# Order of the two opening loads on the scalar queue, and the grouping of the final output stores for the second token half

A Trainium2 kernel in Tile, reviewed for correctness before it was run.

## The reference

~~~python
import jax, jax.numpy as jnp
from jax import lax
import numpy as np
D_MODEL = 2048
BATCH = 1
SEQ = 512
DEPTH = 2
HEAD_DIM = 128
N_HEADS_NA = 6
N_HEADS_DIL = 6
N_HEADS_MEM = 4
W_NA = N_HEADS_NA * HEAD_DIM
W_DIL = N_HEADS_DIL * HEAD_DIM
W_MEM = N_HEADS_MEM * HEAD_DIM
MIX_WIDTH = W_NA + W_DIL + W_MEM
IN_SPLITS = (W_NA,) * 4 + (W_DIL,) * 4 + (W_MEM,) * 2
IN_COLS = sum(IN_SPLITS)
N_MEM = 256
GRID_W = 64
NA_WIN_ROWS = 8
NA_WIN_COLS = 16
NA_QCOL_BLOCK = 16
NA_KCOL_BLOCK = 32
DIL_CONFIGS = ((128, 1), (512, 4), (2048, 16))
ROPE_THETA = 10000.0
EPS = 1e-6
NEG = -1e30
SCALE = HEAD_DIM ** -0.5
kernel_name = "hybrid_natten_dilated_memory_encoder"
def rms_norm(x, g):
    xf = x.astype(jnp.float32)
    y = xf * lax.rsqrt(jnp.mean(xf * xf, axis=-1, keepdims=True) + EPS)
    return (y * g.astype(jnp.float32)).astype(x.dtype)
def rope(x, pos):
    half = HEAD_DIM // 2
    inv = ROPE_THETA ** (-jnp.arange(half, dtype=jnp.float32) / half)
    ang = pos.astype(jnp.float32)[:, None] * inv[None, :]
    cos = jnp.cos(ang)[None, :, None, :]
    sin = jnp.sin(ang)[None, :, None, :]
    xf = x.astype(jnp.float32)
    x1, x2 = xf[..., :half], xf[..., half:]
    return jnp.concatenate([x1 * cos - x2 * sin, x2 * cos + x1 * sin], axis=-1).astype(x.dtype)
def neighbourhood_attention(q, k, v, rpb):
    B, T, H, hd = q.shape
    rows = T // GRID_W
    win_r = min(NA_WIN_ROWS, rows)
    n_cb = GRID_W // NA_QCOL_BLOCK
    def grid(a):
        return a.reshape(B, rows, GRID_W, H, hd).transpose(1, 0, 3, 2, 4)
    qg, kg, vg = grid(q), grid(k), grid(v)
    qcol = np.arange(GRID_W).reshape(n_cb, NA_QCOL_BLOCK)
    kstart = np.clip(np.arange(n_cb) * NA_QCOL_BLOCK - NA_WIN_COLS // 2, 0, GRID_W - NA_KCOL_BLOCK)
    kcol = kstart[:, None] + np.arange(NA_KCOL_BLOCK)[None, :]
    cstart = np.clip(qcol - NA_WIN_COLS // 2, 0, GRID_W - NA_WIN_COLS)
    col_ok = (kcol[:, None, :] >= cstart[:, :, None]) & (kcol[:, None, :] < cstart[:, :, None] + NA_WIN_COLS)
    dc_idx = np.clip(kcol[:, None, :] - qcol[:, :, None], -(NA_WIN_COLS - 1), NA_WIN_COLS - 1) + NA_WIN_COLS - 1
    rpb32 = rpb.astype(jnp.float32)
    def one_row(r):
        rs = jnp.clip(r - win_r // 2, 0, rows - win_r)
        k_rows = lax.dynamic_slice_in_dim(kg, rs, win_r, axis=0)
        v_rows = lax.dynamic_slice_in_dim(vg, rs, win_r, axis=0)
        k_blk = k_rows[:, :, :, kcol]
        v_blk = v_rows[:, :, :, kcol]
        q_blk = qg[r].reshape(B, H, n_cb, NA_QCOL_BLOCK, hd)
        s = jnp.einsum('bhcqd,wbhcjd->bhcqwj', q_blk, k_blk).astype(jnp.float32) * SCALE
        dr_idx = rs + jnp.arange(win_r) - r + NA_WIN_ROWS - 1
        bias = rpb32[:, dr_idx[None, None, :, None], dc_idx[:, :, None, :]]
        s = jnp.where(col_ok[:, :, None, :], s + bias[None], NEG)
        p = jax.nn.softmax(s.reshape(B, H, n_cb, NA_QCOL_BLOCK, win_r * NA_KCOL_BLOCK), axis=-1)
        p = p.reshape(s.shape).astype(v.dtype)
        o = jnp.einsum('bhcqwj,wbhcjd->bhcqd', p, v_blk)
        return o.reshape(B, H, GRID_W, hd)
    out = lax.map(one_row, jnp.arange(rows))
    return out.transpose(1, 0, 3, 2, 4).reshape(B, T, H, hd)
def banded_attention(q, k, v, half):
    lead = q.shape[:-2]
    L, hd = q.shape[-2], q.shape[-1]
    nb = -(-L // half)
    Lp = nb * half
    nl = len(lead)
    qb = jnp.pad(q, [(0, 0)] * nl + [(0, Lp - L), (0, 0)]).reshape(*lead, nb, half, hd)
    def key_blocks(a):
        c = jnp.pad(a, [(0, 0)] * nl + [(half, Lp - L + half), (0, 0)]).reshape(*lead, nb + 2, half, hd)
        return jnp.concatenate([c[..., :-2, :, :], c[..., 1:-1, :, :], c[..., 2:, :, :]], axis=-2)
    kb, vb = key_blocks(k), key_blocks(v)
    qpos = np.arange(Lp).reshape(nb, half)
    kpos = (np.arange(nb)[:, None] - 1) * half + np.arange(3 * half)[None, :]
    ok = (np.abs(kpos[:, None, :] - qpos[:, :, None]) <= half) & (kpos[:, None, :] >= 0) & (kpos[:, None, :] < L)
    s = jnp.einsum('...nqd,...nkd->...nqk', qb, kb).astype(jnp.float32) * SCALE
    s = jnp.where(ok, s, NEG)
    lse = jax.nn.logsumexp(s, axis=-1)
    p = jnp.exp(s - lse[..., None]).astype(v.dtype)
    o = jnp.einsum('...nqk,...nkd->...nqd', p, vb)
    return o.reshape(*lead, Lp, hd)[..., :L, :], lse.reshape(*lead, Lp)[..., :L]
def dilated_attention(q, k, v):
    B, T, H, hd = q.shape
    outs, lses = [], []
    for window, dil in DIL_CONFIGS:
        half = (window // 2) // dil
        L = T // dil
        def stream(a):
            return a.reshape(B, L, dil, H, hd).transpose(0, 2, 3, 1, 4)
        o, lse = banded_attention(stream(q), stream(k), stream(v), half)
        outs.append(o.transpose(0, 3, 1, 2, 4).reshape(B, T, H, hd))
        lses.append(lse.transpose(0, 3, 1, 2).reshape(B, T, H))
    w = jax.nn.softmax(jnp.stack(lses), axis=0)
    out = jnp.sum(w[..., None] * jnp.stack(outs).astype(jnp.float32), axis=0)
    return out.astype(q.dtype)
def memory_attention(q, mk, mv):
    s = jnp.einsum('bthd,bmhd->bhtm', q, mk).astype(jnp.float32) * SCALE
    p = jax.nn.softmax(s, axis=-1).astype(mv.dtype)
    return jnp.einsum('bhtm,bmhd->bthd', p, mv)
def setup_inputs(seed: int = 0) -> dict:
    key = jax.random.key(seed)
    ks = jax.random.split(key, 10)
    f32 = jnp.float32
    x = jax.random.normal(ks[0], (BATCH, SEQ, D_MODEL), f32)
    mem = jax.random.normal(ks[1], (BATCH, N_MEM, D_MODEL), f32)
    norm_g = 1.0 + 0.02 * jax.random.normal(ks[2], (DEPTH, D_MODEL), f32)
    w_in = jax.random.normal(ks[3], (DEPTH, D_MODEL, IN_COLS), f32) * D_MODEL ** -0.5
    na_rpb = 0.02 * jax.random.normal(ks[4], (DEPTH, N_HEADS_NA, 2 * NA_WIN_ROWS - 1, 2 * NA_WIN_COLS - 1), f32)
    mem_norm_g = 1.0 + 0.02 * jax.random.normal(ks[5], (D_MODEL,), f32)
    w_mem_kv = jax.random.normal(ks[6], (DEPTH, D_MODEL, 2 * W_MEM), f32) * D_MODEL ** -0.5
    w_out = jax.random.normal(ks[7], (DEPTH, MIX_WIDTH, D_MODEL), f32) * MIX_WIDTH ** -0.5
    final_g = 1.0 + 0.02 * jax.random.normal(ks[8], (D_MODEL,), f32)
    return {"x": x, "mem": mem, "norm_g": norm_g, "w_in": w_in, "na_rpb": na_rpb,
            "mem_norm_g": mem_norm_g, "w_mem_kv": w_mem_kv, "w_out": w_out, "final_g": final_g}
def reference(x, mem, norm_g, w_in, na_rpb, mem_norm_g, w_mem_kv, w_out, final_g):
    B, T, _ = x.shape
    pos = jnp.arange(T)
    offsets = np.cumsum(IN_SPLITS)[:-1].tolist()
    mem_n = rms_norm(mem, mem_norm_g)
    def heads(a, n):
        return a.reshape(a.shape[0], a.shape[1], n, HEAD_DIM)
    for l in range(DEPTH):
        h = rms_norm(x, norm_g[l])
        z = h @ w_in[l]
        na_q, na_k, na_v, na_g, dl_q, dl_k, dl_v, dl_g, m_q, m_g = jnp.split(z, offsets, axis=-1)
        o_na = neighbourhood_attention(heads(na_q, N_HEADS_NA), heads(na_k, N_HEADS_NA),
                                       heads(na_v, N_HEADS_NA), na_rpb[l]).reshape(B, T, W_NA)
        o_dl = dilated_attention(rope(heads(dl_q, N_HEADS_DIL), pos), rope(heads(dl_k, N_HEADS_DIL), pos),
                                 heads(dl_v, N_HEADS_DIL)).reshape(B, T, W_DIL)
        mk, mv = jnp.split(mem_n @ w_mem_kv[l], 2, axis=-1)
        o_m = memory_attention(heads(m_q, N_HEADS_MEM), heads(mk, N_HEADS_MEM),
                               heads(mv, N_HEADS_MEM)).reshape(B, T, W_MEM)
        y = jnp.concatenate([o_na * jax.nn.silu(na_g), o_dl * jax.nn.silu(dl_g), o_m * jax.nn.silu(m_g)], axis=-1)
        x = x + y @ w_out[l]
    return rms_norm(x, final_g)
_drawn_inputs = setup_inputs
def setup_inputs(seed=0):
    import zlib
    import numpy as np
    out = dict(_drawn_inputs(seed))
    spreads = {}
    factors = {'norm_g': 8.0, 'na_rpb': 8.0, 'mem_norm_g': 8.0, 'final_g': 2.864}
    for name, (base, spread) in spreads.items():
        noise = np.random.default_rng([zlib.crc32(name.encode()), seed]).standard_normal(out[name].shape)
        drawn = base * np.exp(spread * noise) if base else spread * noise
        out[name] = __import__('jax').numpy.asarray(drawn.astype(out[name].dtype))
    for name, factor in factors.items():
        out[name] = (out[name] * factor).astype(out[name].dtype)
    return out
~~~

## The kernel before

This version passed the check below.

~~~python
import math
from contextlib import ExitStack
import concourse.bass as bass
import concourse.tile as tile
from concourse import mybir
from concourse.masks import make_identity
from concourse._compat import with_exitstack
F32 = mybir.dt.float32
F32R = mybir.dt.float32r
I32 = mybir.dt.int32
BF16 = mybir.dt.bfloat16
AF = mybir.ActivationFunctionType
ALU = mybir.AluOpType
AX = mybir.AxisListType
PSUM = bass.MemoryType.PSUM
DRAM = bass.MemoryType.DRAM
P = 128
T = 512
D = 2048
KO = D // P
NL = 2
H_NA, H_DL, H_M = 6, 6, 4
NMEM = 256
SCALE = P ** -0.5
EPS = 1e-6
NEG = -1e30
ROWS = 8
W_HALF = 1024
W_BUFS = 4
AHEAD = 3
U_BUFS = 66
QK_PAIRS = 3
PAIRS = 4
TWO = {(s, h): QK_PAIRS for s, n in (("naq", 6), ("dlq", 6)) for h in range(n)}
TWO |= {("g", j): QK_PAIRS if j == 0 else PAIRS for j in range(0, 14, 2)}
PLAIN = 2
LAST = 2
WARM = 13
NA_TIMES = (7.0, 1.2, 3.0)
DIL_TIMES = (11.0, 1.3, 4.0)
MEM_TIMES = (4.0, 0.7, 3.5)
FIRST_LOADS = (0, 3, 2, 2, 2, 2, 2, 2)
SEQ = (
    [("v", 0)]
    + [("mv", 0)]
    + [("mk", h) for h in range(H_M)]
    + [("mq", h) for h in range(H_M)]
    + [(s, h) for h in range(4) for s in ("naq", "nak")]
    + [("v", 1)]
    + [(s, h) for h in range(4, 6) for s in ("naq", "nak")]
    + [(s, h) for h in range(2) for s in ("dlq", "dlk")]
    + [("v", 2)]
    + [(s, h) for h in range(2, 6) for s in ("dlq", "dlk")]
    + [("g", j) for j in range(16)]
    + [("o", j) for j in range(16)]
)
WPOS = {}
for _key in SEQ:
    WPOS[_key] = sum(4 if s in ("v", "mv") else 1 for s, _ in SEQ[:len(WPOS)])
MIX = [("m", h) for h in range(H_M)] + [("na", h) for h in range(H_NA)] + [("dl", h) for h in range(H_DL)]
NA_KB = [(0, 2), (0, 3), (1, 4), (2, 4)]
NA_COL = [0, 8, 24, 32]
NA_WIN = [128, 64, 64, 0]
NA_MASK = [0, 1, 1, 2]
NA_W = 256
@with_exitstack
def hybrid_kernel(ctx: ExitStack, tc: tile.TileContext, xT, memT, gains, rpbw, wts, cs_tab, dil_tab, na_tab, outT):
    nc = tc.nc
    cpool = ctx.enter_context(tc.tile_pool(name="cpool", bufs=1))
    sb = ctx.enter_context(tc.tile_pool(name="sb", bufs=2))
    ps = ctx.enter_context(tc.tile_pool(name="ps", bufs=1, space=PSUM))
    dpool = ctx.enter_context(tc.tile_pool(name="dpool", bufs=1, space=DRAM))
    uid = [0]
    def nm(s):
        uid[0] += 1
        return f"{s}_{uid[0]}"
    def f32t(tag, bufs, n=T):
        return sb.tile([P, n], F32, tag=tag, bufs=bufs, name=nm(tag))
    def f32rt(tag, bufs, n=T):
        return sb.tile([P, n], F32R, tag=tag, bufs=bufs, name=nm(tag))
    def u32():
        return f32t("u", U_BUFS)
    def u32r():
        return f32rt("u", U_BUFS)
    def tmp(n=T):
        return sb.tile([P, T], F32, tag="tmp", bufs=4, name=nm("tmp"))[:, :n]
    def x_tile(n):
        tag = ("p", "p", "p", "p", "pth", "pth", "ptl", "ptl")[n % 8]
        return f32t(tag, 4 if tag == "p" else 2)
    def acc_bank():
        return ps.tile([P, T], F32, tag="acc", bufs=4, name=nm("acc"))
    def sc_bank():
        return ps.tile([P, T], F32, tag="sc", bufs=3, name=nm("sc"))
    def stat():
        return sb.tile([P, 1], F32, tag="stat", bufs=24, name=nm("stat"))
    ones = cpool.tile([P, P], F32, tag="ones", name="ones")
    nc.gpsimd.memset(ones, 1.0)
    warm = cpool.tile([P, 1], F32, tag="warm", name="warm")
    eps = cpool.tile([P, 1], F32, tag="eps", name="eps")
    nc.gpsimd.memset(eps, EPS)
    x0 = x_tile(0)
    nc.scalar.dma_start(out=x0, in_=xT[0])
    g_sb = cpool.tile([P, 4 * KO], F32, tag="g_sb", name="g_sb")
    nc.scalar.dma_start(out=g_sb, in_=gains)
    ident = cpool.tile([P, P], F32, tag="ident", name="ident")
    make_identity(nc, ident)
    nc.scalar.activation(warm, ones[:, 0:1], AF.Exp)
    dil_sb = cpool.tile([P, 7 * P], F32, tag="dil_sb", name="dil_sb")
    rstd = cpool.tile([P, T], F32, tag="rstd", name="rstd")
    rstd_tok = cpool.tile([P, 4], F32, tag="rstd_tok", name="rstd_tok")
    rstd_m = cpool.tile([P, NMEM], F32, tag="rstd_m", name="rstd_m")
    rstd_mtok = cpool.tile([P, 2], F32, tag="rstd_mtok", name="rstd_mtok")
    ssq = cpool.tile([P, T], F32, tag="ssq", name="ssq")
    bank = sc_bank()
    for _ in range(WARM):
        nc.tensor.matmul(bank[:, :P], lhsT=ones, rhs=ones, start=True, stop=True)
    xs = dpool.tile([KO, P, T], F32, tag="xs", name="xs")
    ys = dpool.tile([KO, P, T], F32, tag="ys", name="ys")
    stream = []
    for layer in range(NL):
        at = 0
        twos = dict(TWO)
        twos.update({("o", j): PAIRS for j in range(PLAIN, KO if layer + 1 < NL else KO - LAST, 2)})
        second = False
        for key in SEQ:
            tiles = 4 if key[0] in ("v", "mv") else 1
            if second:
                second = False
            elif key in twos:
                two = {"at": at, "ns": twos[key]}
                stream += [(layer, key, part) for part in (
                    (at, 1), ("a", two), (at + 1, 1), ("b", two), ("s2 s4", two), ("s1 s3", two))]
                second = True
            else:
                stream += [(layer, key, (at + i // 2, i % 2)) for i in range(2 * tiles)]
            at += tiles
    ready = []
    used = [0]
    def load_half(layer, at, half, pieces, between):
        raw, hi, lo = f32t("wr", W_BUFS, W_HALF), f32rt("wh", W_BUFS, W_HALF), f32rt("wl", W_BUFS, W_HALF)
        n = W_HALF // pieces
        for c in range(0, W_HALF, n):
            nc.sync.dma_start(out=raw[:, c:c + n], in_=wts[layer, at, :, half * W_HALF + c:half * W_HALF + c + n])
            if c == 0:
                between()
            split(raw[:, c:c + n], hi[:, c:c + n], lo[:, c:c + n])
        return hi, lo
    def next_half(layer, key):
        n = used[0]
        assert stream[n][:2] == (layer, key)
        while len(ready) < min(n + 1 + AHEAD, len(stream)):
            m = len(ready)
            if isinstance(stream[m][2][0], str):
                ready.append(combine(stream[m][0], *stream[m][2]))
                continue
            def load_xs():
                for _ in range(FIRST_LOADS[m] if m < len(FIRST_LOADS) else 0):
                    load_x()
            if m > 0:
                load_xs()
            ready.append(load_half(stream[m][0], *stream[m][2], 2 if m == 0 else 1,
                                   load_xs if m == 0 else lambda: None))
        used[0] += 1
        w, ready[n] = ready[n], None
        return w
    def combine(layer, part, two):
        hi, lo = f32rt("wh", W_BUFS, W_HALF), f32rt("wl", W_BUFS, W_HALF)
        c = two["ns"] * P
        if part == "a":
            for i, name in enumerate("ab"):
                two[name] = f32t("wr", W_BUFS, W_HALF)
                nc.sync.dma_start(out=two[name], in_=wts[layer, two["at"] + i, :, :W_HALF])
            return split(two["a"], hi, lo)
        a, b = two["a"], two["b"]
        if part == "b":
            split(b[:, c:], hi[:, c:], lo[:, c:])
            a1, a2, b1, b2 = a[:, :c], a[:, T:T + c], b[:, :c], b[:, T:T + c]
            for out, x, y in ((b2, b1, b2), (b1, b1, a1), (a1, a1, b2), (a2, a2, a1)):
                nc.vector.tensor_tensor(out, x, y, ALU.add)
            return hi, lo
        w = a if part == "s2 s4" else b
        split(*(x.rearrange("p (h c) -> p h c", h=2)[:, :, :c] for x in (w, hi, lo)))
        return hi, lo
    def split(x, hi, lo):
        nc.scalar.copy(hi, x)
        nc.vector.tensor_tensor(lo, x, hi.bitcast(F32), ALU.subtract)
        return hi, lo
    def split_scaled(x, g, hi, lo):
        nc.scalar.activation(hi, x, AF.Copy, scale=g)
        nc.vector.scalar_tensor_tensor(lo, x, g, hi.bitcast(F32), ALU.mult, ALU.subtract)
        return hi, lo
    clock = [0.0]
    steps = []
    def pump():
        while steps and steps[0][0] <= clock[0]:
            steps.pop(0)[1]()
    def flush():
        while steps:
            steps.pop(0)[1]()
    def mm3(out, a, b, start, stop, parts=((0, 0), (0, 1), (1, 0)), shared=False):
        for n, (i, j) in enumerate(parts):
            nc.tensor.matmul(out, lhsT=a[i], rhs=b[j], start=start and n == 0, stop=stop and n == 2,
                             skip_group_check=shared)
        clock[0] += 3 * out.shape[-1] / 2400.0
    def gemm_t(l, key, act, n=T, beside=None):
        acc = acc_bank()
        for half in range(2):
            hi, lo = next_half(l, key)
            for k8 in range(8):
                if beside is not None and k8 % 4 == 0:
                    beside()
                ko = half * 8 + k8
                sl = slice(k8 * P, (k8 + 1) * P)
                mm3(acc[:, :n], (hi[:, sl], lo[:, sl]), act[ko], ko == 0, ko == KO - 1)
                pump()
        return acc
    def gemm_two(l, key, act, mixed, ns, take, tile2=lambda: f32t("pth", 2)):
        first, second, part = acc_bank(), acc_bank(), sc_bank()
        n = T // 2
        left, right = slice(0, n), slice(n, T)
        def plain(acc, w, k8s, kos, start=False):
            for k8, ko in zip(k8s, kos):
                sl = slice(k8 * P, (k8 + 1) * P)
                mm3(acc, (w[0][:, sl], w[1][:, sl]), act[ko], start and k8 == 0, False)
                pump()
        def product(out, w, c0, b, start=False, stop=False, shared=False):
            for i in range(ns):
                sl = slice(c0 + i * P, c0 + (i + 1) * P)
                mm3(out, (w[0][:, sl], w[1][:, sl]), b(i), start and i == 0, stop and i == ns - 1, shared=shared)
                pump()
        def half_of(k, ts):
            return lambda i: (act[k + i][0][:, ts], act[k + i][1][:, ts])
        def mixed_of(c):
            return lambda i: (mixed[i][c // 2][0][:, c % 2 * n:(c % 2 + 1) * n],
                              mixed[i][c // 2][1][:, c % 2 * n:(c % 2 + 1) * n])
        others = [k for k in range(8) if k % 4 >= ns]
        plain(first, next_half(l, key), range(8), range(8, KO), True)
        w = next_half(l, key)
        e1, e2, u2 = tile2(), tile2(), tmp(n)
        product(part[:, left], w, 0, half_of(0, left), start=True, stop=True, shared=True)
        nc.scalar.copy(e1[:, left], part[:, left])
        product(first[:, left], w, T, half_of(4, left))
        plain(first, w, others, others)
        plain(second, next_half(l, key), range(8), range(8, KO), True)
        w = next_half(l, key)
        plain(second, w, others, others)
        product(second[:, left], w, T, mixed_of(2), stop=True)
        w = next_half(l, key)
        product(part[:, left], w, 0, mixed_of(1), stop=True, shared=True)
        nc.scalar.copy(u2, part[:, left])
        product(first[:, right], w, T, half_of(4, right), stop=True)
        w = next_half(l, key)
        product(part[:, right], w, T, mixed_of(0), stop=True, shared=True)
        nc.vector.tensor_tensor(e1[:, right], part[:, right], u2, ALU.add)
        product(part[:, left], w, 0, mixed_of(3), stop=True, shared=True)
        nc.scalar.copy(e2[:, left], part[:, left])
        nc.vector.tensor_tensor(e1, first, e1, ALU.add)
        take(0, e1)
        nc.vector.tensor_tensor(e2[:, right], part[:, right], e2[:, left], ALU.add)
        nc.vector.tensor_tensor(e2, second, e2, ALU.subtract)
        take(1, e2)
    def seldom(work):
        turns = iter(range(100))
        return lambda: work() if next(turns) % 2 else None
    def whole(x):
        y = tmp()
        nc.vector.tensor_tensor(y, x[0].bitcast(F32), x[1].bitcast(F32), ALU.add)
        return y
    def mix_pair(y, z, tile2=lambda: f32t("p", 4)):
        n = T // 2
        c, d = tile2(), tile2()
        nc.vector.tensor_tensor(c[:, :n], y[:, :n], y[:, n:], ALU.subtract)
        nc.vector.scalar_tensor_tensor(c[:, n:], c[:, :n], -1.0, z[:, n:], ALU.mult, ALU.subtract)
        nc.vector.tensor_tensor(d[:, n:], z[:, n:], y[:, n:], ALU.subtract)
        nc.vector.tensor_tensor(d[:, :n], z[:, :n], c[:, n:], ALU.add)
        return split(c, u32r(), u32r()), split(d, u32r(), u32r())
    def gemm_v(l, key, act, ntok, hook=None, ko_first=False):
        accs = [acc_bank() for _ in range(ntok)]
        for q in range(8):
            hi, lo = next_half(l, key)
            if hook is not None:
                hook(q)
            if hook is not None and q == 0 and ko_first:
                for kk in range(2):
                    ts = [slice(t * P, (t + 1) * P) for t in range(ntok)]
                    sl = slice(kk * 512, (kk + 1) * 512)
                    for i, j in ((0, 0), (0, 1), (1, 0)):
                        w = (hi, lo)[j][:, sl]
                        for t in range(ntok):
                            nc.tensor.matmul(accs[t], lhsT=act[kk][i][:, ts[t]], rhs=w,
                                             start=kk + i + j == 0, stop=False)
                clock[0] += 6 * ntok * 512 / 2400.0
                continue
            for t in range(ntok):
                ts = slice(t * P, (t + 1) * P)
                for kk in range(2):
                    ko = 2 * q + kk
                    sl = slice(kk * 512, (kk + 1) * 512)
                    mm3(accs[t], (act[ko][0][:, ts], act[ko][1][:, ts]), (hi[:, sl], lo[:, sl]),
                        ko == 0, ko == KO - 1)
                    pump()
        return accs
    def add_square(src, first, n=T, acc=None):
        acc = ssq if acc is None else acc
        if first:
            nc.scalar.activation(acc[:, :n], src, AF.Square)
        else:
            sq = tmp(n)
            nc.scalar.activation(sq, src, AF.Square)
            eng = nc.vector if acc is ssq else nc.gpsimd
            eng.tensor_tensor(acc[:, :n], acc[:, :n], sq, ALU.add)
    def rsqrt(out, src_ps, n):
        a = sb.tile([P, 4], F32, tag="rs", bufs=4, name=nm("rs"))[:, :n]
        nc.vector.tensor_scalar(a, src_ps, 1.0 / D, EPS, ALU.mult, ALU.add)
        u = sb.tile([P, 4], F32, tag="rs", bufs=4, name=nm("rs"))[:, :n]
        nc.vector.tensor_scalar(out.bitcast(I32), a.bitcast(I32), -0.5, 1597463007.0, ALU.mult, ALU.add)
        for _ in range(3):
            nc.vector.tensor_tensor(u, out, out, ALU.mult)
            nc.vector.scalar_tensor_tensor(u, u, -0.5, a, ALU.mult, ALU.mult)
            nc.vector.scalar_tensor_tensor(out, u, 1.5, out, ALU.add, ALU.mult)
    def rms_sums(tok, n, *accs):
        nt = n // P
        pt = sc_bank()
        for t in range(nt):
            for i, acc in enumerate(accs):
                nc.tensor.matmul(pt[:, t:t + 1], lhsT=acc[:, t * P:(t + 1) * P], rhs=ones[:, 0:1],
                                 start=i == 0, stop=i == len(accs) - 1)
        rsqrt(tok, pt[:, :nt], nt)
        dg = tmp()
        for t in range(nt):
            c = slice(t * P, (t + 1) * P)
            nc.vector.tensor_scalar(dg[:, c], ident, tok[:, t:t + 1], None, ALU.mult)
        return dg
    def rms_rows(bc, dg, n):
        pb = sc_bank()
        for t in range(n // P):
            c = slice(t * P, (t + 1) * P)
            nc.tensor.matmul(pb[:, c], lhsT=ones, rhs=dg[:, c], start=True, stop=True)
        if bc is not None:
            nc.scalar.copy(bc, pb[:, :n])
        return pb
    def attend(name, q, score, v, order, first, gap, wait):
        out, probs, pts, bank = [], {}, {}, []
        def scores(qt):
            probs[qt] = score(qt)
        def transposes(n):
            tr = sc_bank()
            qs = order[n][1]
            w = len(qs) * P
            for i, (qt, col) in enumerate(qs):
                nc.tensor.transpose(tr[:, i * P:(i + 1) * P], probs[qt][:, col:col + P], ident)
            clock[0] += len(qs) * 0.107
            pts[n] = split(tr[:, :w], f32rt("pth", 2)[:, :w], f32rt("ptl", 2)[:, :w])
        def values(n):
            kt, qs = order[n]
            if n == 0:
                out.append(u32())
                bank.append(ps.tile([P, T], F32, tag="pv", bufs=1, name=nm("pv")))
            c0 = qs[0][0] * P
            mm3(bank[0][:, c0:c0 + len(qs) * P], v[kt], pts.pop(n), n == 0, n == len(order) - 1,
                ((0, 0), (1, 0), (0, 1)))
            if n == len(order) - 1:
                nc.scalar.copy(out[0], bank[0])
                nc.scalar.dma_start(out=ys[MIX.index(name)], in_=out[0])
        at = clock[0] + first
        for qt in range(4):
            steps.append((at, lambda qt=qt: scores(qt)))
            at += gap
        at += wait
        for n in range(len(order) + 1):
            if n < len(order):
                steps.append((at, lambda n=n: transposes(n)))
            if n > 0:
                steps.append((at, lambda n=n - 1: values(n)))
            at += 2 * gap
        steps.sort(key=lambda s: s[0])
    def softmax(s, neg_max, scale, src):
        l = stat()
        nc.scalar.activation(s, src, AF.Exp, bias=neg_max, scale=scale, accum_out=l)
        r = stat()
        nc.vector.reciprocal(r, l)
        nc.vector.tensor_scalar(s, s, r, None, ALU.mult)
    def biased_scores(q, k, qt, k0, w, bias, s):
        sc = sc_bank()
        qs = slice(qt * P, (qt + 1) * P)
        mm3(sc[:, :w], (q[0][:, qs], q[1][:, qs]), (k[0][:, k0:k0 + w], k[1][:, k0:k0 + w]), True, True)
        neg_max = stat()
        nc.vector.tensor_tensor_reduce(out=s, in0=sc[:, :w], in1=bias, scale=-1.0, scalar=3e38,
                                       op0=ALU.add, op1=ALU.min, accum_out=neg_max)
        softmax(s, neg_max, -1.0, s)
    def na_head(l, h, q, k, v, namask):
        e = sb.tile([P, 384], F32, tag="e", bufs=2, name=nm("e"))
        nc.sync.dma_start(out=e, in_=rpbw[l, h])
        nab = sb.tile([P, 3 * NA_W], F32, tag="nab", bufs=1, name=nm("nab"))
        def score(cb):
            m = slice(NA_MASK[cb] * NA_W, (NA_MASK[cb] + 1) * NA_W)
            if cb != 2:
                nc.gpsimd.tensor_tensor(nab[:, m], e[:, NA_WIN[cb]:NA_WIN[cb] + NA_W], namask[NA_MASK[cb]],
                                        ALU.add)
            s = f32t("p", 4)
            k0 = NA_COL[cb] * ROWS
            at = k0 - NA_KB[cb][0] * P
            if at:
                nc.gpsimd.memset(s[:, :at], 0.0)
                nc.gpsimd.memset(s[:, at + NA_W:at + NA_W + at], 0.0)
            biased_scores(q, k, cb, k0, NA_W, nab[:, m], s[:, at:at + NA_W])
            return s
        order = []
        for kt in (0, 3, 1, 2):
            order.append((kt, [(cb, (kt - NA_KB[cb][0]) * P) for cb in range(4) if NA_KB[cb][0] <= kt < NA_KB[cb][1]]))
        attend(("na", h), q, score, v, order, *NA_TIMES)
    def dil_head(h, q, k, v):
        def score(qt):
            s = f32t("p", 4)
            biased_scores(q, k, qt, 0, T, dil_sb[:, (3 - qt) * P:(7 - qt) * P], s)
            return s
        attend(("dl", h), q, score, v, [(kt, [(qt, kt * P) for qt in range(4)]) for kt in range(4)], *DIL_TIMES)
    def mem_head(h, q, mk, v):
        def score(qt):
            sc = sc_bank()
            qs = slice(qt * P, (qt + 1) * P)
            mm3(sc[:, :NMEM], (q[0][:, qs], q[1][:, qs]), mk, True, True)
            neg_max = stat()
            nc.vector.tensor_reduce(neg_max, sc[:, :NMEM], AX.X, ALU.max, negate=True)
            s = f32t("p", 4)
            softmax(s[:, :NMEM], neg_max, 1.0, sc[:, :NMEM])
            return s
        attend(("m", h), q, score, v, [(kt, [(qt, kt * P) for qt in range(4)]) for kt in range(2)], *MEM_TIMES)
    def act_tile(l, ko, x):
        return split_scaled(x, g_sb[:, l * KO + ko:l * KO + ko + 1], u32r(), u32r())
    xraw = [x0]
    diag = []
    squared = [0]
    def load_x():
        x = x_tile(len(xraw))
        nc.sync.dma_start(out=x, in_=xT[len(xraw)])
        xraw.append(x)
    act = []
    def next_act(l):
        ko = len(act)
        x = x_tile(ko)
        nc.sync.dma_start(out=x, in_=xs[ko])
        act.append(act_tile(l, ko, x))
    for l in range(NL):
        mem = []
        macc = sb.tile([P, NMEM], F32, tag="e", bufs=2, name=nm("macc")) if l == 0 else None
        def memory_tile():
            raw = u32()
            k2 = len(mem) // 2
            nc.sync.dma_start(out=raw.rearrange("p (k n) -> p k n", k=2),
                              in_=memT[2 * k2:2 * k2 + 2].rearrange("k p n -> p k n"))
            hi, lo = u32r(), u32r()
            for i in range(2):
                ko, c = 2 * k2 + i, slice(i * NMEM, (i + 1) * NMEM)
                mem.append(split_scaled(raw[:, c], g_sb[:, 2 * KO + ko:2 * KO + ko + 1], hi[:, c], lo[:, c]))
                if l == 0:
                    add_square(raw[:, c], ko == 0, NMEM, macc)
        def beside_first(q):
            if l > 0:
                while len(act) < min(2 * q + 6, KO):
                    next_act(l)
            else:
                tiles = range(len(act), min(2 * q + 4, KO))
                for ko in tiles:
                    act.append(act_tile(0, ko, xraw[ko]))
                while squared[0] < (0, 2, 5, 8, 11, 14, 16, 16)[q]:
                    add_square(xraw[squared[0]], squared[0] == 0)
                    squared[0] += 1
            if q >= 4:
                memory_tile()
            at = 6 if l == 0 else 3
            if q == at:
                diag.append(rms_sums(rstd_tok, T, ssq))
            if q == at + 1:
                rms_rows(rstd, diag.pop(), T)
        def beside_mv(q):
            if q < 4:
                memory_tile()
        def scaled(x, scale, out):
            nc.vector.scalar_tensor_tensor(out, x, scale, rstd, ALU.mult, ALU.mult)
            return split(out, u32r(), u32r())
        def turned(x, scale):
            u = tmp()
            nc.vector.scalar_tensor_tensor(u[64:], x[:64], scale, rope_s[:64], ALU.mult, ALU.mult)
            nc.vector.scalar_tensor_tensor(u[:64], x[64:], scale, rope_s[64:], ALU.mult, ALU.mult)
            nc.vector.scalar_tensor_tensor(x, x, scale, rope_c, ALU.mult, ALU.mult)
            nc.vector.tensor_tensor(x, x, u, ALU.add)
            return split(x, u32r(), u32r())
        def qk_tiles(key, rotate):
            out = []
            def take(i, x):
                scale = (SCALE, 1.0)[i]
                out.append(turned(x, scale) if rotate else scaled(x, scale, x))
            gemm_two(l, key, act, mixed, QK_PAIRS, take, u32)
            return out
        mixed = []
        def mix_acts():
            i = len(mixed)
            if i < QK_PAIRS:
                mixed.append(mix_pair(whole(act[i]), whole(act[4 + i]), u32))
        def v_split(accs, scales):
            out = []
            for t, acc in enumerate(accs):
                out.append(split_scaled(acc, scales[:, t:t + 1], u32r(), u32r()))
            return out
        def head_v(v, i):
            return [(hi[:, i * P:(i + 1) * P], lo[:, i * P:(i + 1) * P]) for hi, lo in v]
        def memory_heads():
            accs = gemm_v(l, ("mv", 0), mem, 2, beside_mv)
            mk = []
            for h in range(H_M):
                if h % 2 == 0:
                    hi, lo = u32r(), u32r()
                t = tmp(NMEM)
                c = slice((h % 2) * NMEM, (h % 2 + 1) * NMEM)
                if h == 0 and l == 0:
                    diag.append(rms_sums(rstd_mtok, NMEM, macc))
                acc = gemm_t(l, ("mk", h), mem, NMEM)
                if h == 0:
                    if l == 0:
                        rms_rows(rstd_m, diag.pop(), NMEM)
                    mv = v_split(accs, rstd_mtok)
                nc.vector.tensor_tensor(t, acc[:, :NMEM], rstd_m, ALU.mult)
                mk.append(split(t, hi[:, c], lo[:, c]))
            for h in range(H_M):
                q = scaled(gemm_t(l, ("mq", h), act, beside=seldom(mix_acts)), SCALE, tmp())
                mem_head(h, q, mk[h], head_v(mv, h))
        for n in range(H_NA + H_DL):
            if n % 4 == 0:
                v = v_split(gemm_v(l, ("v", n // 4), act, 4, beside_first if n == 0 else None,
                                   n == 0 and l == 0), rstd_tok)
            if n == 0:
                memory_heads()
                masks = [u32(), u32()]
                nc.sync.dma_start(out=masks[0], in_=na_tab[:, :T])
                nc.sync.dma_start(out=masks[1][:, :NA_W], in_=na_tab[:, T:])
                namask = [masks[0][:, :NA_W], masks[0][:, NA_W:], masks[1][:, :NA_W]]
            if n == H_NA - 1:
                if l == 0:
                    nc.sync.dma_start(out=dil_sb, in_=dil_tab)
                rope_c, rope_s = u32(), u32()
                for table, rows in ((rope_c, cs_tab[0]), (rope_s, cs_tab[1])):
                    nc.sync.dma_start(out=table, in_=rows)
                    nc.gpsimd.tensor_tensor(table, table, rstd, ALU.mult)
            if n < H_NA:
                na_head(l, n, *qk_tiles(("naq", n), False), head_v(v, n % 4), namask)
            else:
                dil_head(n - H_NA, *qk_tiles(("dlq", n - H_NA), True), head_v(v, n % 4))
        gated = []
        def head():
            y = u32()
            nc.sync.dma_start(out=y, in_=ys[len(gated)])
            gated.append(y)
            return y
        def gate(z, y):
            e = tmp()
            nc.vector.tensor_tensor(e, z, rstd, ALU.mult)
            nc.scalar.activation(e, e, AF.Silu)
            nc.vector.tensor_tensor(y, y, e, ALU.mult)
        for j in range(KO):
            if ("g", j) in TWO:
                y = [head(), head()]
                gemm_two(l, ("g", j), act, mixed, TWO["g", j], lambda i, z: gate(z, y[i]), u32)
                if j == 0:
                    for i in range(QK_PAIRS, PAIRS):
                        mixed.append(mix_pair(whole(act[i]), whole(act[4 + i])))
            elif ("g", j - 1) not in TWO:
                y = head()
                gate(gemm_t(l, ("g", j), act), y)
        assert not steps
        mix = [split(y, u32r(), u32r()) for y in gated]
        act = []
        out = []
        mixed = []
        def load_old(j):
            old = f32t("p", 4)
            nc.sync.dma_start(out=old, in_=xT[j] if l == 0 else xs[j])
            return old
        def new_x(j, x):
            add_square(x, j == 0)
            if l + 1 < NL:
                nc.sync.dma_start(out=xs[j], in_=x)
            else:
                nc.scalar.activation(x, x, AF.Copy, scale=g_sb[:, 3 * KO + j:3 * KO + j + 1])
                out.append(x)
        for j in range(PLAIN):
            old = load_old(j)
            acc = gemm_t(l, ("o", j), mix)
            x = u32()
            nc.vector.tensor_tensor(x, acc, old, ALU.add)
            new_x(j, x)
            for i in range(j * PAIRS // PLAIN, (j + 1) * PAIRS // PLAIN):
                mixed.append(mix_pair(gated[i], gated[PAIRS + i]))
        end = KO if l + 1 < NL else KO - LAST
        for j in range(PLAIN, end, 2):
            olds = [load_old(j), load_old(j + 1)]
            def take(i, e):
                x = u32()
                nc.vector.tensor_tensor(x, e, olds[i], ALU.add)
                new_x(j + i, x)
            gemm_two(l, ("o", j), mix, mixed, PAIRS, take)
            if l + 1 < NL and j == end - 4:
                for _ in range(4):
                    next_act(l + 1)
        mixed = None
    cols = range(KO - LAST, KO)
    olds, ws = {}, {}
    for j in cols:
        olds[j] = u32()
        nc.sync.dma_start(out=olds[j], in_=xs[j])
        out.append(u32())
    n = T // 2
    spans = [slice(0, n), slice(n, T)]
    squares = [[ssq[:, ts]] for ts in spans]
    def project(half, j, between=None):
        ts = spans[half]
        acc = acc_bank()
        if j not in ws:
            ws[j] = [next_half(NL - 1, ("o", j)) for _ in range(2)]
        for ko in range(KO):
            w, sl = ws[j][ko // 8], slice(ko % 8 * P, (ko % 8 + 1) * P)
            mm3(acc[:, :n], (w[0][:, sl], w[1][:, sl]), (mix[ko][0][:, ts], mix[ko][1][:, ts]), ko == 0, ko == KO - 1)
            if between is not None and ko == 5:
                between()
        x = out[j][:, ts]
        nc.vector.tensor_tensor(x, acc[:, :n], olds[j][:, ts], ALU.add)
        sq = tmp(n)
        nc.scalar.activation(sq, x, AF.Square)
        squares[half].append(sq)
        nc.scalar.activation(x, x, AF.Copy, scale=g_sb[:, 3 * KO + j:3 * KO + j + 1])
    nc.scalar.activation(warm, out[KO - LAST - 1][:, 0:1], AF.Abs_reciprocal_sqrt)
    def scales(half):
        pb = sc_bank()[:, :n]
        for i, sq in enumerate(squares[half]):
            nc.tensor.matmul(pb, lhsT=ones, rhs=sq, start=i == 0, stop=i == LAST)
        r, a, u = tmp(n), f32t("p", 4)[:, :n], f32t("p", 4)[:, :n]
        nc.scalar.activation(r, pb, AF.Abs_reciprocal_sqrt, bias=eps, scale=1.0 / D)
        nc.vector.tensor_scalar(a, pb, 1.0 / D, EPS, ALU.mult, ALU.add)
        nc.vector.tensor_tensor(u, r, r, ALU.mult)
        nc.vector.scalar_tensor_tensor(u, u, -0.5, a, ALU.mult, ALU.mult)
        nc.vector.scalar_tensor_tensor(r, u, 1.5, r, ALU.add, ALU.mult)
        return r
    def finish(half, bc):
        ts = spans[half]
        j0 = 0
        for k in (1, 3, 4, 4, 4):
            y = f32t("wr", W_BUFS, W_HALF).rearrange("p (j n) -> p j n", j=4)
            for j in range(k):
                nc.vector.tensor_tensor(y[:, j], out[j0 + j][:, ts], bc, ALU.mult)
            nc.sync.dma_start(out=outT[j0:j0 + k, :, ts].rearrange("j p n -> p j n"), in_=y[:, :k])
            j0 += k
    for j in cols:
        project(0, j)
    for j in cols:
        project(1, j, (lambda: finish(0, scales(0))) if j == cols[0] else None)
    finish(1, scales(1))
GRID_W, CB = 64, 16
def _tables(np):
    tok = np.arange(T).reshape(ROWS, GRID_W).T.reshape(T)
    half = P // 2
    inv = np.power(np.float32(10000.0), -np.arange(half, dtype=np.float32) / np.float32(half)).astype(np.float32)
    ang = tok.astype(np.float32)[None, :] * inv[:, None]
    cos, sin = np.cos(ang).astype(np.float32), np.sin(ang).astype(np.float32)
    cs = np.stack([np.concatenate([cos, cos]), np.concatenate([sin, -sin])])
    c, r = np.divmod(np.arange(P), ROWS)
    dlt = ((r[None, None] - r[:, None, None]) * GRID_W + (np.arange(7)[None, :, None] - 3) * CB
           + c[None, None] - c[:, None, None])
    n = (np.abs(dlt) <= 64).astype(int) + ((dlt % 4 == 0) & (np.abs(dlt) <= 256)) + (dlt % 16 == 0)
    dil = np.array([NEG, 0.0, math.log(2.0), math.log(3.0)], np.float32)[n].reshape(P, 7 * P)
    na = []
    for cb in (0, 1, 3):
        start = np.clip(cb * CB + c - CB // 2, 0, GRID_W - CB)
        kc = NA_COL[cb] + np.arange(NA_W) // ROWS
        ok = (kc[None] >= start[:, None]) & (kc[None] < start[:, None] + CB)
        na.append(np.where(ok, 0.0, NEG).astype(np.float32))
    return tok, cs, dil, np.concatenate(na, axis=1)
def _layout(np, i):
    tok, cs, dil, na = _tables(np)
    w_in, w_kv, w_out = (np.asarray(i[k], np.float32) for k in ("w_in", "w_mem_kv", "w_out"))
    start = {}
    at = 0
    for name, width in zip(("naq", "nak", "nav", "nag", "dlq", "dlk", "dlv", "dlg", "mq", "mg"),
                           (768,) * 8 + (512,) * 2):
        start[name] = at
        at += width
    wts = np.empty((NL, 80, P, D), np.float32)
    for l in range(NL):
        at = 0
        vcols = np.concatenate([w_in[l][:, start["nav"]:start["nav"] + 768],
                                w_in[l][:, start["dlv"]:start["dlv"] + 768]], axis=1)
        rows = np.concatenate([np.arange(P) + {"m": 12, "na": 0, "dl": 6}[s] * P + h * P for s, h in MIX])
        for s, j in SEQ:
            if s in ("v", "mv"):
                a = w_kv[l][:, 512:] if s == "mv" else vcols[:, j * 512:(j + 1) * 512]
                wts[l, at:at + 4] = a.reshape(4, 4, P, 512).transpose(0, 2, 1, 3).reshape(4, P, D)
                at += 4
                continue
            if s == "mk":
                a = w_kv[l][:, j * P:(j + 1) * P]
            elif s == "o":
                a = w_out[l][rows, j * P:(j + 1) * P]
            elif s == "g":
                head, h = MIX[j]
                c0 = start[head + "g"] + h * P if head != "m" else start["mg"] + h * P
                a = w_in[l][:, c0:c0 + P]
            else:
                a = w_in[l][:, start[s] + j * P:start[s] + (j + 1) * P]
            wts[l, at] = a.reshape(KO, P, P).transpose(1, 0, 2).reshape(P, D)
            at += 1
    gains = np.concatenate([np.asarray(g, np.float32).reshape(KO, P).T for g in
                            (i["norm_g"][0], i["norm_g"][1], i["mem_norm_g"], i["final_g"])], axis=1)
    pad = np.pad(np.asarray(i["na_rpb"], np.float32), ((0, 0), (0, 0), (0, 0), (16, 16)))
    rpbw = np.stack([pad[:, :, 7 - r:15 - r, 15 - c:63 - c].swapaxes(2, 3) for c in range(CB) for r in range(ROWS)],
                    axis=2).reshape(NL, H_NA, P, 48 * ROWS)
    return {
        "xT": np.ascontiguousarray(np.asarray(i["x"], np.float32)[0][tok].T).reshape(KO, P, T),
        "memT": np.ascontiguousarray(np.asarray(i["mem"], np.float32)[0].T).reshape(KO, P, NMEM),
        "gains": np.ascontiguousarray(gains),
        "rpbw": np.ascontiguousarray(rpbw),
        "wts": wts,
        "cs": np.ascontiguousarray(cs),
        "dil": np.ascontiguousarray(dil),
        "na": np.ascontiguousarray(na),
    }, tok
def kernel(**inputs):
    import numpy as np
    import concourse.bacc as bacc
    from concourse.bass_utils import run_bass_kernel_spmd
    arrays, tok = _layout(np, inputs)
    nc = bacc.Bacc("TRN2", target_bir_lowering=False, num_devices=1, dynamic_dma_scratch_size=1024)
    feeds, args = {}, []
    for name, a in arrays.items():
        feeds[f"in_{name}"] = a
        args.append(nc.dram_tensor(f"in_{name}", a.shape, F32, kind="ExternalInput").ap())
    args.append(nc.dram_tensor("outT", (KO, P, T), F32, kind="ExternalOutput").ap())
    with tile.TileContext(nc) as tc:
        hybrid_kernel(tc, *args)
    r = run_bass_kernel_spmd(nc, [feeds], core_ids=[0])
    got = np.asarray(r.results[0]["outT"]).reshape(D, T)
    out = np.empty((1, T, D), np.float32)
    out[0, tok] = got.T
    return out
~~~

## The change

The start of the kernel now issues the small `gains` load ahead of the first activation tile on the scalar DMA queue, so the scale factors arrive early. At the end, `finish` picks its store group sizes by half. The first half keeps (1, 3, 4, 4, 4). The second, which nothing follows, uses (2, 4, 4, 3, 2, 1), so the last stores are small and the tail after the last multiply is short.

~~~diff
--- before.py
+++ after.py
@@ -97,12 +97,12 @@
     nc.gpsimd.memset(ones, 1.0)
     warm = cpool.tile([P, 1], F32, tag="warm", name="warm")
     eps = cpool.tile([P, 1], F32, tag="eps", name="eps")
     nc.gpsimd.memset(eps, EPS)
+    g_sb = cpool.tile([P, 4 * KO], F32, tag="g_sb", name="g_sb")
+    nc.scalar.dma_start(out=g_sb, in_=gains)
     x0 = x_tile(0)
     nc.scalar.dma_start(out=x0, in_=xT[0])
-    g_sb = cpool.tile([P, 4 * KO], F32, tag="g_sb", name="g_sb")
-    nc.scalar.dma_start(out=g_sb, in_=gains)
     ident = cpool.tile([P, P], F32, tag="ident", name="ident")
     make_identity(nc, ident)
     nc.scalar.activation(warm, ones[:, 0:1], AF.Exp)
     dil_sb = cpool.tile([P, 7 * P], F32, tag="dil_sb", name="dil_sb")
@@ -642,9 +642,9 @@
         return r
     def finish(half, bc):
         ts = spans[half]
         j0 = 0
-        for k in (1, 3, 4, 4, 4):
+        for k in ((1, 3, 4, 4, 4), (2, 4, 4, 3, 2, 1))[half]:
             y = f32t("wr", W_BUFS, W_HALF).rearrange("p (j n) -> p j n", j=4)
             for j in range(k):
                 nc.vector.tensor_tensor(y[:, j], out[j0 + j][:, ts], bc, ALU.mult)
             nc.sync.dma_start(out=outT[j0:j0 + k, :, ts].rearrange("j p n -> p j n"), in_=y[:, :k])
~~~

## The check

The check is the build for the chip, then a run in the instruction-level simulator with its race detector on. The run must end, and the outputs must be finite and agree with the reference within bounds. The ways it can end:

A. it passes
B. a data race: two accesses to the same memory (SBUF, PSUM or DRAM) that nothing orders, a PSUM bank conflict among them
C. a semaphore race: a wait that different increments can meet, or an increment or clear that is not ordered with a wait and can change what the wait sees
D. deadlock or hang: instructions wait on each other for ever, whether the build finds the cycle, the simulator stops, or the run times out
E. NaN or inf turns up in an output or on the way
F. wrong values: finite, but they differ from the reference by more than the check allows
G. a read of memory that was never written or still holds another tile's data, or an access out of bounds
H. the build refuses the kernel: no space, an operand or instruction that the hardware rules do not allow, or a check of the builder such as low-precision accumulation
I. the chip stops the program with an error

## The review, before the run

The change touches two places. No arithmetic instruction gets a new operand, so the review follows the buffers and index ranges behind them.

**Group sizes and indices in `finish`.** For half 1 the sizes sum to 2+4+4+3+2+1 = 16 = KO. `j0` runs 0, 2, 6, 10, 13, 15, and the groups end at 2, 6, 10, 13, 15, 16. Every row of `outT` is written exactly once for columns 256:512, and none is out of range. Half 0 still sums to 16. The tuple is indexed by `half`, and the only calls are `finish(0, scales(0))` and `finish(1, scales(1))`.

**Length of `out`.** In the last layer `new_x` appends for j = 0..13, since `end` is KO - LAST = 14. The tail loop then appends two tiles, so `out[15]` exists. Both of its halves are filled by `project` before `finish(1, ...)`.

**Staging tile.** `y` is a "wr" tile of 1024 floats viewed as four rows of 256. The largest k is 4, so it fits. The store reads only `y[:, :k]`, and the loop writes exactly rows 0..k-1. The unwritten rows of a k = 1, 2 or 3 group are never read. Sizes 1 and 3 already occurred in the earlier version; k = 2 gives the same three-dimensional pattern.

**"wr" slots.** The tag has 4 buffers. The tail now uses 5 + 6 = 11 tiles instead of 10. Each tile is written by VectorE, read by one store, then released. Reuse waits on that store's completion, as the fifth tile already did.

A held slot could cause a deadlock, but none is held. `project(0, j)` takes all four final weight halves into `ws`, and those keep only `wh` and `wl` tiles. Their `raw` tiles are free after `split`, and the stream has ended. The "a" and "b" tiles of the last `gemm_two` are also finished with. No store waits on a later "wr" tile, so there is no cycle.

**DRAM ordering.** The two halves write disjoint columns of `outT`, and groups within a half write disjoint rows. The row boundaries now differ between halves, but interleaved address ranges existed before with identical groupings. Conservative tracking could add a wait but cannot remove a needed one.

**Opening loads.** `g_sb` has its own slot in `cpool`. `x0` is still the first "p" tile, because `x_tile(0)` is the first of that tag to be written. The two loads have different sources and destinations. `act_tile(0, 0, xraw[0])` reads both, and tracked dependencies make it wait for each load. Nothing assumes that `x0` lands before `g_sb`; completion within a queue was never the ordering used. The list `xraw = [x0]` is unchanged, so later `load_x` calls keep their index.

**Semaphores.** The kernel writes no increments or waits by hand. The extra store is one more tracked DMA.

**PSUM.** No bank is added or moved. The shared `part` bank in `gemm_two` relies on the order of its left and right products. The same bank serialises them and that code is untouched. `scales` still takes its bank from "sc".

**Engine order around `finish(0)`.** It is still called inside `project(1, 14)` at `ko == 5`. It reads columns 0:256 of `out`, while the later `project` writes go to columns 256:512.

**Numerics.** Each output element is still `out[j][:, ts] * bc`, one multiply. Only the grouping of stores differs, so the values match the version that passed.

The place that deserves least trust is the "wr" rotation in the tail, with six tiles over four slots while half 0 stores may still be in flight. The release on store completion closes it.

Chances: A 96%, B 1%, C 0.5%, D 1%, E 0.2%, F 0.5%, G 0.3%, H 0.4%, I 0.1%.

Forecast: A.

## The result

The version passed the check. It also gave the right result on a Trainium2 chip.

## An earlier try

An earlier version of this change deadlocked:

~~~text
DeadlockException: Deadlock detected!
Tile nab_500_2250 (needed by I-2314, InstTensorTensor from kernel.py::399) is waiting for a slot of tag 'nab' of pool 'sb' (bufs=1); all of that tag's slots are held by nab_438_1969.
Tile sc_395_1749 (needed by I-1750, InstMatmult from kernel.py::203) is waiting for a slot of tag 'sc' of pool 'ps' (bufs=3); all of that tag's slots are held by sc_380_1713, sc_385_1725, sc_390_1737.
Tile p_382_1719 (needed by I-1721, InstActivation from kernel.py::380) is waiting for a slot of tag 'p' of pool 'sb' (bufs=4); all of that tag's slots are held by p_362_1671, p_367_1683, p_372_1695, p_377_1707.
Tile e_622_2818 (needed by I-2819, InstDMACopy from kernel.py::394) is waiting for a slot of tag 'e' of pool 'sb' (bufs=2); all of that tag's slots are held by e_499_2248, e_561_2534.
Tile wr_479_2150 (needed by I-2151, InstDMACopy from kernel.py::173) is waiting for a slot of tag 'wr' of pool 'sb' (bufs=4); all of that tag's slots are held by wr_428_1903, wr_429_1905, wr_430_1928, wr_471_2120.
[cut]
~~~

From that version to this one:

~~~diff
--- before.py
+++ after.py
@@ -32,7 +32,6 @@
 QK_PAIRS = 3
 PAIRS = 4
 TWO = {(s, h): QK_PAIRS for s, n in (("naq", 6), ("dlq", 6)) for h in range(n)}
-TWO["mq", 2] = QK_PAIRS
 TWO |= {("g", j): QK_PAIRS if j == 0 else PAIRS for j in range(0, 14, 2)}
 PLAIN = 2
 LAST = 2
@@ -523,12 +522,9 @@
                     mv = v_split(accs, rstd_mtok)
                 nc.vector.tensor_tensor(t, acc[:, :NMEM], rstd_m, ALU.mult)
                 mk.append(split(t, hi[:, c], lo[:, c]))
-            for h in range(2):
+            for h in range(H_M):
                 q = scaled(gemm_t(l, ("mq", h), act, beside=seldom(mix_acts)), SCALE, tmp())
                 mem_head(h, q, mk[h], head_v(mv, h))
-            def take(i, x):
-                mem_head(2 + i, scaled(x, SCALE, x), mk[2 + i], head_v(mv, 2 + i))
-            gemm_two(l, ("mq", 2), act, mixed, QK_PAIRS, take, u32)
         for n in range(H_NA + H_DL):
             if n % 4 == 0:
                 v = v_split(gemm_v(l, ("v", n // 4), act, 4, beside_first if n == 0 else None,
~~~

## Which parts matter

Each of these was run through the same check:

- the change without its part at lines 101 to 104 (from `x0 = x_tile(0)`) of the kernel before: passed the check
- the change without its part at lines 646 to 646 (from `for k in (1, 3, 4, 4, 4):`) of the kernel before: passed the check

## Why

The change moves one load and regroups some stores. Both left-out runs passed, so each part passes this check alone. The full version passed with both together.

**Group sizes.** `(2, 4, 4, 3, 2, 1)` sums to 16 = `KO`, so `j0` takes 0, 2, 6, 10, 13, 15. With `outT[j0:j0 + k, :, ts]`, each row of the second half's columns is stored exactly once. A list summing to 15 would leave row 15 of columns 256:512 unwritten. A group of 5 would overrun the view `rearrange("p (j n) -> p j n", j=4)`, which has four rows of 256. These slips are reasoned from the code, not run.

**What the stores read.** The loop writes `y[:, j]` for `j` below `k`, and the store reads `y[:, :k]`, so unwritten rows are never read. `out` has 14 tiles from `new_x` and two from the tail. `project(1, j)` runs for both tail columns before `finish(1, scales(1))`.

**The "wr" slots.** The tail draws 5 + 6 tiles from four slots. Each is filled by VectorE, read by one store and then released, and Tile makes the next first write wait for that store. `project(0, j)` has already taken the last four weight halves, and `ws` keeps only `hi` and `lo`, so no raw tile is held. Keeping several `y` tiles alive for one later store could have closed a cycle. Here none is kept.

**The opening loads.** `g_sb` has its own `cpool` slot, and `x0` is still the first "p" tile written. `act_tile` reads both, and Tile orders each load before it. The Trainium skill, in "DMA: Bandwidth & Descriptors", says that sharing a queue does not order two transfers' completion. The code never relied on that order.

**The earlier try.** Moving to this version removes only the pairing of memory-query heads 2 and 3, so that pairing is what deadlocked.
- There `take(0, e1)` and `take(1, e2)` queue both heads with no matmul between them, so `clock[0]` is the same. By `MEM_TIMES`, both heads' scores fall at 4.0, 4.7, 5.4 and 6.1, and the first transposes at 10.3.
- After sorting, eight scores precede any transpose, but "p" has four slots. One `mem_head` score draws five names (`sc`, `neg_max`, `p`, two stats), which fits the printed numbers 362, 367, 372, 377 and 382.
- In code order come the holders p_362 to p_377, then p_382 (I-1721), then sc_395 (I-1750), then the transposes.
- I-1721, the exponential that reads sc_380, waits for a "p" slot. Those slots are freed only by the transposes.
- The transposes' `tr = sc_bank()` has tag "sc", so it must come after sc_395. That tile waits for a bank held by sc_380, sc_385 or sc_390, which closes the cycle.
- The "nab", "e" and "wr" waits concern tiles with higher numbers and read as consequences.

In the present version each head follows its own `gemm_t`, which advances the clock by 16 × 0.64 = 10.24. The next head's first score is therefore due at least 14.24 after the previous head was queued. The previous head's two transpose steps are due at 10.3 and 11.7, so the memory heads need only four "p" tiles at a time.

**Not settled.** No timings are shown, so whether either part saves time is open. The cut message does not print the transposes; their place follows from the code.

## On a chip

The version also gave the right result on a Trainium2 chip, so for that run the chip agreed with the simulator. The chip run does not by itself show that every ordering holds under other DMA timings. That rests on Tile's tracked dependencies, and on the skill's DMA page, which says data has landed only when the full completion increment has arrived.

## The review in hindsight

The forecast was right. Three steps decided it: the running count of `j0` to 16, the check that the largest group is 4 rows, and the argument that `ws` "keep only `wh` and `wl` tiles", which frees all four "wr" slots before `finish`. The two left-out runs agree with its treatment of the parts as independent.

One sentence is loose: "No arithmetic instruction gets a new operand". The regrouping sends some multiplies to other rows of `y`, so their output operands do change. The input operands do not, and the review checked the rows separately, so nothing followed from it.

The review named the "wr" rotation as the least trusted place, and that was reasonable for this diff. The cycle in the earlier try lay in "p" and "sc", in code this version does not contain, so the review could not have been expected to trace it.

## What to carry to other kernels

When stores are regrouped, add up the group sizes, compare the largest with the staging tile, and check that every staging tile is released by its own store. When two pieces of deferred work are queued from one point, write out their due times and count the tiles needed before the first release. The earlier try needed eight "p" tiles from four slots, and the release itself needed a bank from a tag already waited on.
